# A change to a kernel

A Trainium2 kernel in Tile for eight cores. Each change is traced through the code before it is run; then its result is given, and at the end why.

## The inputs

From the reference program:

~~~python
D_MODEL = 1024
BATCH = 1
SEQ = 1024
DEPTH = 1
D_CONV = D_MODEL // 2
D_POOL = D_MODEL // 2
D_SC = D_MODEL // 2
CONV_A_K = 31
SC_K = 3
POOL_WINDOWS = (2, 4, 8, 16)
N_POOL_GROUPS = len(POOL_WINDOWS)
POOL_GROUP_DIM = D_POOL // N_POOL_GROUPS
POOL_OUT_DIM = D_MODEL // N_POOL_GROUPS
MAX_WINDOW = max(POOL_WINDOWS)
N_BRANCH = 3
PROJ_SPLITS = (D_CONV, 2 * D_CONV, 2 * D_CONV + D_POOL, 2 * D_CONV + D_POOL + D_SC,
               2 * D_CONV + D_POOL + 2 * D_SC, 2 * D_CONV + D_POOL + 3 * D_SC)
D_IN_PROJ = 2 * D_CONV + D_POOL + 3 * D_SC + N_BRANCH * D_MODEL
N_MEM = 256
XATTN_HEADS = 4
XATTN_HEAD_DIM = D_MODEL // XATTN_HEADS
MOE_GROUPS = 4
EXPERTS_PER_GROUP = 4
N_EXPERTS = MOE_GROUPS * EXPERTS_PER_GROUP
EXPERT_TOP_K = 2
D_EXPERT = D_MODEL // 4
EPS = 1e-6
kernel_name = "hybrid_gated_conv_pool_shortconv_hiermoe"
~~~

The reference program's inputs, by name, type and shape, before any split over the cores:

~~~text
x: bfloat16 [1, 1024, 1024]
mem: bfloat16 [1, 256, 1024]
norm_mix_g: bfloat16 [1, 1024]
w_in: bfloat16 [1, 1024, 6144]
conv_a_w: bfloat16 [1, 31, 512]
conv_a_b: bfloat16 [1, 512]
ln_a_g: bfloat16 [1, 512]
ln_a_b: bfloat16 [1, 512]
w_a_out: bfloat16 [1, 512, 1024]
w_pool_grp: bfloat16 [1, 4, 128, 256]
pool_scale: bfloat16 [1, 1024]
conv_c_w: bfloat16 [1, 3, 512]
w_c_out: bfloat16 [1, 512, 1024]
w_o: bfloat16 [1, 1024, 1024]
norm_x_g: bfloat16 [1, 1024]
norm_mem_g: bfloat16 [1, 1024]
w_xq: bfloat16 [1, 1024, 1024]
w_xkv: bfloat16 [1, 1024, 2048]
w_xo: bfloat16 [1, 1024, 1024]
norm_ffn_g: bfloat16 [1, 1024]
w_rg: bfloat16 [1, 1024, 4]
b_rg: bfloat16 [1, 4]
w_re: bfloat16 [1, 1024, 16]
b_re: bfloat16 [1, 16]
w_e_gate: bfloat16 [1, 16, 1024, 256]
w_e_up: bfloat16 [1, 16, 1024, 256]
w_e_down: bfloat16 [1, 16, 256, 1024]
norm_f_g: bfloat16 [1024]
~~~

## The kernel

This version passes the check below.

~~~python
from contextlib import ExitStack
from concourse import mybir, bass
AF = mybir.ActivationFunctionType
OP = mybir.AluOpType
AX = mybir.AxisListType
F32 = mybir.dt.float32
F16 = mybir.dt.float16
BF = mybir.dt.bfloat16
GROUPS = [list(range(8))]
P = 128
HALO = 32
NT = P + HALO
CAP = 48
EPS = 1e-6
QORD = (0, 2, 1, 3)
WARM0 = 9
WARM1 = 6
WARM2 = 8
WARM3 = 4
def input_shard_spec():
    return {}
def kernel(tc, ins, outs):
    nc = tc.nc
    pid = nc.sync.partition_id()
    pid_v = nc.vector.partition_id()
    V, S, G, T = nc.vector, nc.scalar, nc.gpsimd, nc.tensor
    x = ins["x"][0]
    w_in = ins["w_in"][0]
    with ExitStack() as stack:
        per = stack.enter_context(tc.sbuf_pool(name="per", bufs=1))
        wst = stack.enter_context(tc.sbuf_pool(name="wst", bufs=7))
        tmp = stack.enter_context(tc.sbuf_pool(name="tmp", bufs=2))
        pp = stack.enter_context(tc.psum_pool(name="ps", bufs=6))
        pt = stack.enter_context(tc.psum_pool(name="pt", bufs=2))
        ET = mybir.EngineType
        order = ExitStack()
        order.enter_context(tc.manual_schedule(engines={ET.PE, ET.DVE, ET.Activation, ET.Pool}))
        collectives = ExitStack()
        phase = ExitStack()
        cur_pool = [phase.enter_context(tc.sbuf_pool(name="early", bufs=1))]
        def tile(shape, dt, name, tag=None):
            return cur_pool[0].tile(shape, dt, name=name, tag=tag or name)
        def keep(shape, dt, name):
            return per.tile(shape, dt, name=name, tag=name)
        def hl(shape, name):
            return tmp.tile(shape, F16, name=name, tag="hl", bufs=6)
        def big(shape, name, dt=F32):
            return tmp.tile(shape, dt, name=name, tag="b4", bufs=5)
        def psum(shape, dt=F32):
            return pp.tile(shape, dt, name="mm", tag="mm")
        def psum_t(shape, dt=F32):
            return pt.tile(shape, dt, name="tr", tag="tr")
        def stream(shape):
            return wst.tile(shape, BF, name="wchunk", tag="wchunk")
        def load_half(t, w, c0, o0):
            nc.sync.dma_start(out=t[:, :, o0:o0 + 256], in_=w[:, c0:c0 + 256].rearrange("(k p) c -> p k c", p=P))
        def load_chunk(w, c0):
            t = stream([P, 8, 512])
            nc.sync.dma_start(out=t[:], in_=w[:, c0:c0 + 512].rearrange("(k p) c -> p k c", p=P))
            return t
        def bc(ap, n, axis):
            sh = list(ap.shape)
            sh.insert(axis, n)
            return ap.unsqueeze(axis).to_broadcast(sh)
        x_tok = tile([P, 1024], BF, "x_tok")
        nc.sync.dma_start(out=x_tok[:], in_=x[bass.ds(pid * P, P), :])
        x_hal = tile([HALO, 1024], BF, "x_hal")
        nc.sync.dma_start(out=x_hal[:], in_=x[bass.ds(((pid + 7) % 8) * P + (P - HALO), HALO), :])
        vec_at = {}
        def load_vecs(t, names, eng):
            row = 0
            for name, n in names:
                src = ins[name]
                if name == "conv_c_w":
                    src = src[0].rearrange("k (a b) -> (k a) b", b=P)
                else:
                    src = src.rearrange("o (a b) -> (o a) b", b=P)
                eng.dma_start(out=t[row:row + n, :], in_=src)
                vec_at[name] = (t, row)
                row += n
        vec_1 = keep([24, P], BF, "vec_1")
        load_vecs(vec_1, (("norm_mix_g", 8), ("conv_a_b", 4), ("conv_c_w", 12)), nc.scalar)
        vec_b = keep([124, P], BF, "vec_b")
        nc.scalar.dma_start(out=vec_b[:], in_=ins["conv_a_w"][0].rearrange("k (a b) -> (k a) b", b=P))
        wv = stream([P, 8, 512])
        wg = stream([P, 8, 512])
        for o0 in (0, 256):
            load_half(wv, w_in, o0, o0)
            load_half(wg, w_in, 512 + o0, o0)
        wu = load_chunk(w_in, 1024)
        wcx = load_chunk(w_in, 1536)
        wcc_w = load_chunk(w_in, 2560)
        mem_t = tile([P, 2, 1024], BF, "mem_t")
        nc.sync.dma_start(out=mem_t[:], in_=ins["mem"][0].rearrange("(a p) d -> p a d", p=P))
        wkv = tile([P, 8, 2, P], BF, "wkv")
        for j in range(2):
            nc.sync.dma_start(
                out=wkv[:, :, j, :],
                in_=ins["w_xkv"][0][:, bass.ds(pid * P + j * 1024, P)].rearrange("(k p) c -> p k c", p=P))
        wcb = load_chunk(w_in, 2048)
        dum = keep([P, 512], BF, "dum")
        V.memset(dum[:], 0.0)
        act0 = keep([P, 1], F32, "act0")
        S.activation(act0[:], dum[:, 0:1], AF.Tanh)
        def warm(n):
            ps = psum_t([P, 512])
            for _ in range(n):
                T.matmul(ps[:], dum[:, 0:P], dum[:], start=True, stop=True)
        idf = keep([P, P], F32, "idf")
        V.memset(idf[:], 1.0)
        G.affine_select(out=idf[:], in_=idf[:], pattern=[[-1, P]], compare_op=OP.is_equal, fill=0.0, base=0,
                        channel_multiplier=1)
        jp1 = keep([P, 16], F32, "jp1")
        G.iota(jp1[:], pattern=[[1, 16]], base=1, channel_multiplier=0, allow_small_or_imprecise_dtypes=True)
        vec_2 = keep([40, P], BF, "vec_2")
        load_vecs(vec_2, (("norm_mem_g", 8), ("pool_scale", 8), ("ln_a_g", 4), ("ln_a_b", 4), ("norm_x_g", 8),
                          ("norm_ffn_g", 8)), nc.gpsimd)
        kv = tile([P, 8, 1024], F16, "kv")
        ccx = collectives.enter_context(tc.collective(replica_groups=GROUPS, shared_outs=[kv[:]], sems=1))
        rsx = keep([P, 2], F32, "rsx")
        V.memset(rsx[:], 1.0)
        nhalf = keep([P, 2], F32, "nhalf")
        V.memset(nhalf[:], -0.5)
        ones = keep([P, P], F32, "ones")
        V.memset(ones[:], 1.0)
        mtab = keep([P, 8], F32, "mtab")
        V.memset(mtab[:], 1.0)
        V.memset(mtab[:, 0:1], 0.0)
        idb = keep([P, P], BF, "idb")
        V.tensor_copy(idb[:], idf[:])
        idh = keep([P, P], F16, "idh")
        V.tensor_copy(idh[:], idf[:])
        mask = keep([P, 1], F32, "mask")
        warm(WARM0)
        def pow_mhalf(ap):
            G.tensor_tensor(ap, ap, nhalf[:ap.shape[0], 0:ap.shape[1]], OP.pow)
        vcols = {}
        def vec_cols(t, n):
            ps = psum_t([P, n], BF)
            T.transpose(ps[:], t[:], idb[:n, :n])
            v = keep([P, n], F32, f"vcol{n}")
            V.tensor_copy(v[:], ps[:])
            vcols[id(t)] = v
        def cols(name, i, n):
            t, r = vec_at[name]
            return vcols[id(t)][:, r + i:r + i + n]
        vec_cols(vec_1, 24)
        h_hi = tile([P, 8, NT], F16, "h_hi")
        h_lo = tile([P, 8, NT], F16, "h_lo")
        sq = big([P, 1024], "sq")
        S.activation(sq[:], x_tok[:], AF.Square, accum_out=rsx[:, 0:1])
        sqh = big([P, 1024], "sqh")
        V.scalar_tensor_tensor(sqh[:HALO], x_hal[:], 1.0, x_hal[:], OP.mult, OP.mult, accum_out=rsx[:HALO, 1:2])
        V.tensor_scalar(rsx[:], rsx[:], 1.0 / 1024, EPS, OP.mult, OP.add)
        pow_mhalf(rsx[:])
        xT = keep([P, 8, P], BF, "xT")
        xps = []
        for hf in range(2):
            ps = psum([P, 4, NT], BF)
            for k in range(4):
                c = (hf * 4 + k) * P
                T.transpose(ps[:, k, HALO:NT], x_tok[:, c:c + P], idb[:])
                T.transpose(ps[:, k, 0:HALO], x_hal[:, c:c + P], idb[:HALO, :HALO])
            xps.append(ps)
        h1s = []
        def times_g(q):
            h1 = big([P, 2, NT], "h1")
            V.tensor_tensor(h1[:], xps[q // 2][:, (q % 2) * 2:(q % 2) * 2 + 2], bc(cols("norm_mix_g", q * 2, 2), NT, 2),
                            OP.mult)
            h1s.append(h1)
        V.tensor_copy(mask[:], mtab[:, bass.ds(pid_v, 1)])
        times_g(0)
        V.tensor_tensor(rsx[:, 1:2], rsx[:, 1:2], mask[:], OP.mult)
        dgx = keep([P, NT], F32, "dgx")
        V.tensor_scalar(dgx[:, HALO:], idf[:], rsx[:, 0:1], None, OP.mult)
        V.tensor_scalar(dgx[:HALO, 0:HALO], idf[:HALO, :HALO], rsx[:HALO, 1:2], None, OP.mult)
        times_g(1)
        times_g(2)
        psr = psum_t([P, NT])
        T.matmul(psr[:, HALO:], ones[:], dgx[:, HALO:], start=True, stop=True)
        T.matmul(psr[:, 0:HALO], ones[:HALO, :], dgx[:HALO, 0:HALO], start=True, stop=True)
        rb = keep([P, NT], F32, "rb")
        S.copy(rb[:], psr[:])
        for q in range(4):
            sl = slice(q * 2, q * 2 + 2)
            h1 = h1s[q]
            V.tensor_tensor(h1[:], h1[:], bc(rb[:], 2, 1), OP.mult)
            if q == 0:
                times_g(3)
            S.copy(h_hi[:, sl, :], h1[:])
            V.tensor_tensor(h_lo[:, sl, :], h1[:], h_hi[:, sl, :], OP.subtract)
        for hf in range(2):
            S.copy(xT[:, hf * 4:hf * 4 + 4, :], xps[hf][:, :, HALO:])
        def proj(out, w, c0, lo=0):
            for k in range(8):
                T.matmul(out, w[:, k, c0:c0 + P], h_hi[:, k, lo:], start=(k == 0), stop=False)
                T.matmul(out, w[:, k, c0:c0 + P], h_lo[:, k, lo:], start=False, stop=(k == 7))
        def proj_multi(pss, o, w, cs, first, lo):
            for k in range(8):
                for src in (h_hi, h_lo):
                    for ps, c in zip(pss, cs):
                        T.matmul(ps[:, o, lo:], w[:, k, c * P:c * P + P], src[:, k, lo:],
                                 start=(first and k == 0 and src is h_hi), stop=(k == 7 and src is h_lo),
                                 skip_group_check=True)
        wconv = keep([P, 124], F32, "wconv")
        imask = keep([P, 1], F32, "imask")
        V.tensor_scalar(imask[:], mask[:], -1.0, 1.0, OP.mult, OP.add)
        invc = keep([P, 4, 16], F32, "invc")
        for g, w in enumerate((2, 4, 8, 16)):
            V.tensor_scalar(invc[:, g, :], jp1[:], float(w), None, OP.min)
        V.reciprocal(invc[:], invc[:])
        for g, w in enumerate((2, 4, 8, 16)):
            V.tensor_scalar(invc[:, g, :], invc[:, g, :], -1.0 / w, imask[:], OP.add, OP.mult)
        for g, w in enumerate((2, 4, 8, 16)):
            V.tensor_scalar(invc[:, g, :], invc[:, g, :], 1.0 / w, None, OP.add)
        a_sb = tile([P, 4, NT], F32, "a_sb")
        acv = tile([P, 4, P], F32, "acv")
        def tap(c, k):
            w = wconv[:, k * 4 + c:k * 4 + c + 1]
            src = a_sb[:, c, HALO - 30 + k:HALO - 30 + k + P]
            if c < 2:
                if k == 0:
                    V.tensor_scalar(acv[:, c, :], src, w, cols("conv_a_b", c, 1), OP.mult, OP.add)
                else:
                    V.scalar_tensor_tensor(acv[:, c, :], src, w, acv[:, c, :], OP.mult, OP.add)
            elif k == 0:
                S.activation(acv[:, c, :], src, AF.Identity, scale=w, bias=cols("conv_a_b", c, 1))
            else:
                pr = tmp.tile([P, P], F32, name="cpr", tag="cpr", bufs=6)
                S.activation(pr[:], src, AF.Copy, scale=w)
                G.tensor_tensor(acv[:, c, :], acv[:, c, :], pr[:], OP.add)
        taps_v = [(c, k) for k in range(31) for c in (0, 1)]
        taps_p = [(c, k) for k in range(31) for c in (2, 3)]
        def fill(nv, np_):
            for taps, n in ((taps_p, np_), (taps_v, nv)):
                for c, k in taps[:n]:
                    tap(c, k)
                del taps[:n]
        for cp in ((0, 1), (2, 3)):
            pss = [psum([P, 2, NT]) for _ in cp]
            proj_multi(pss, 0, wv, cp, True, 2)
            proj_multi(pss, 1, wg, cp, False, 2)
            if cp[0] == 0:
                ps = psum_t([P, 124], BF)
                T.transpose(ps[:], vec_b[:], idb[:124, :124])
                V.tensor_scalar(wconv[:], ps[:], 0.5, None, OP.mult)
            else:
                fill(16, 0)
            for c, ps in zip(cp, pss):
                tg = tmp.tile([P, NT], F32, name="tg", tag="tg")
                S.activation(tg[:, 2:], ps[:, 1, 2:], AF.Tanh, scale=0.5)
                V.scalar_tensor_tensor(a_sb[:, c, 2:], tg[:, 2:], 1.0, ps[:, 0, 2:], OP.add, OP.mult)
        u = tile([P, 4, NT], F32, "u")
        PL = HALO - 16
        for g in range(0, 4, 2):
            ps = psum([P, 2, NT])
            proj(ps[:, 0, PL:], wu, g * P, PL)
            proj(ps[:, 1, PL:], wu, (g + 1) * P, PL)
            fill(8, 5)
            S.copy(u[:, g:g + 2, PL:], ps[:, :, PL:])
        vec_cols(vec_2, 40)
        rm = keep([P, 2], F32, "rm")
        for a in range(2):
            sqm = big([P, 1024], "sqm")
            S.activation(sqm[:], mem_t[:, a, :], AF.Square, accum_out=rm[:, a:a + 1])
        wcc = keep([P, 12], F32, "wcc")
        V.tensor_scalar(wcc[:], cols("conv_c_w", 0, 12), 2.0, None, OP.mult)
        cc = tile([P, 4, NT], F32, "cc")
        CL = HALO - 2
        lev = []
        for c in range(4):
            ps = psum([P, 2, NT])
            proj(ps[:, 0, CL:], wcx, c * P, CL)
            proj(ps[:, 1, CL:], wcc_w, c * P, CL)
            step = 1 << c
            cur = lev[-1] if lev else u
            nxt = tile([P, 4 - c, NT], F32, f"lev{c}")
            st = PL + 2 * step - 1
            off = 1 if lev else 0
            G.tensor_tensor(nxt[:, :, st:NT], cur[:, off:, st:NT], cur[:, off:, st - step:NT - step], OP.add)
            lev.append(nxt)
            if c == 0:
                V.tensor_scalar(rm[:], rm[:], 1.0 / 1024, EPS, OP.mult, OP.add)
                pow_mhalf(rm[:])
            fill(5, 3)
            if c == 1:
                dgm = keep([P, 2, P], F32, "dgm")
                for a in range(2):
                    V.tensor_scalar(dgm[:, a, :], idf[:], rm[:, a:a + 1], None, OP.mult)
            cx = tmp.tile([P, NT], F32, name="cx", tag="cx")
            S.copy(cx[:, CL:], ps[:, 0, CL:])
            V.tensor_tensor(cc[:, c, CL:], cx[:, CL:], ps[:, 1, CL:], OP.mult)
        m_hi = tile([P, 8, 256], F16, "m_hi")
        m_lo = tile([P, 8, 256], F16, "m_lo")
        psb = psum([P, 4, P])
        m1s = []
        def mem_lo(q4):
            sl = slice(q4 * 2, q4 * 2 + 2)
            V.tensor_tensor(m_lo[:, sl, :], m1s[q4][:], m_hi[:, sl, :], OP.subtract)
        for q4 in range(4):
            ps = psum([P, 2, 256], BF)
            for k in range(2):
                for a in range(2):
                    c = (q4 * 2 + k) * P
                    T.transpose(ps[:, k, a * P:(a + 1) * P], mem_t[:, a, c:c + P], idb[:])
            m1 = big([P, 2, 256], "m1")
            V.tensor_tensor(m1[:], ps[:], bc(cols("norm_mem_g", q4 * 2, 2), 256, 2), OP.mult)
            m1s.append(m1)
            if q4:
                mem_lo(q4 - 1)
            S.copy(m_hi[:, q4 * 2:q4 * 2 + 2, :], m1[:])
            fill(0, 3)
            proj(psb[:, q4, :], wcb, q4 * P, HALO)
        mem_lo(3)
        psr = psum_t([P, 256])
        for a in range(2):
            T.matmul(psr[:, a * P:(a + 1) * P], ones[:], dgm[:, a, :], start=True, stop=True)
        rbm = keep([P, 256], F32, "rbm")
        S.copy(rbm[:], psr[:])
        kv_my = tile([P, 1024], F16, "kv_my")
        ps = psum([P, 256])
        for k in range(8):
            T.matmul(ps[:], wkv[:, k, 0, :], m_hi[:, k, :], start=(k == 0), stop=False)
            T.matmul(ps[:], wkv[:, k, 0, :], m_lo[:, k, :], start=False, stop=(k == 7))
        fill(3, 4)
        kf = tile([P, 256], F32, "kf")
        V.tensor_tensor(kf[:], ps[:], rbm[:], OP.mult)
        S.copy(kv_my[:, 0:256], kf[:])
        V.tensor_tensor(kv_my[:, 256:512], kf[:], kv_my[:, 0:256], OP.subtract)
        ps = psum([P, 2, P])
        for a in range(2):
            for k in range(8):
                T.matmul(ps[:, a, :], m_hi[:, k, a * P:(a + 1) * P], wkv[:, k, 1, :], start=(k == 0), stop=False)
                T.matmul(ps[:, a, :], m_lo[:, k, a * P:(a + 1) * P], wkv[:, k, 1, :], start=False, stop=(k == 7))
        fill(4, 3)
        for a in range(2):
            S.activation(kv_my[:, 512 + a * P:512 + (a + 1) * P], ps[:, a, :], AF.Copy, scale=rm[:, a:a + 1])
            V.scalar_tensor_tensor(kv_my[:, 768 + a * P:768 + (a + 1) * P], ps[:, a, :], rm[:, a:a + 1],
                                   kv_my[:, 512 + a * P:512 + (a + 1) * P], OP.mult, OP.subtract)
        inc = ccx.remote_dma_broadcast_einops(kv[:], kv_my[:], remote_sem=ccx.sems[0], repeat="R p c -> S p R c")
        ccx.wait_inc(ccx.sems[0], inc, acquire=[kv[:]])
        collectives.close()
        gt = tile([P, 24, P], F32, "gt")
        ps2 = keep([P, 8], F32, "ps2")
        V.tensor_scalar(ps2[:], cols("pool_scale", 0, 8), 2.0, None, OP.mult)
        lnh = keep([P, 8], F32, "lnh")
        V.tensor_scalar(lnh[:], cols("ln_a_g", 0, 8), 0.5, None, OP.mult)
        def gate_tile(ps, wch, j):
            proj(ps[:, j, :], wch, j * P, HALO)
        def gate_evac(i, ps):
            sl = slice(i * 4, i * 4 + 4)
            S.activation(gt[:, sl, :], ps[:], AF.Tanh, scale=0.5)
            if i in (2, 3):
                b = bc(ps2[:, i * 4 - 8:i * 4 - 4], P, 2)
                V.scalar_tensor_tensor(gt[:, sl, :], gt[:, sl, :], 1.0, b, OP.add, OP.mult)
        def short_conv():
            ccv = tile([P, 4, P], F32, "ccv")
            for c in range(4):
                for k in range(3):
                    w = wcc[:, k * 4 + c:k * 4 + c + 1]
                    src = cc[:, c, CL + k:CL + k + P]
                    if k == 0:
                        V.tensor_scalar(ccv[:, c, :], src, w, None, OP.mult)
                    else:
                        V.scalar_tensor_tensor(ccv[:, c, :], src, w, ccv[:, c, :], OP.mult, OP.add)
            V.tensor_tensor(ccv[:], ccv[:], psb[:], OP.mult)
            c_hi = tile([P, 4, P], F16, "c_hi")
            c_lo = tile([P, 4, P], F16, "c_lo")
            S.copy(c_hi[:], ccv[:])
            V.tensor_tensor(c_lo[:], ccv[:], c_hi[:], OP.subtract)
            return c_hi, c_lo
        def pool_diff():
            pm = tile([P, 4, P], F32, "pm")
            for g, w in enumerate((2, 4, 8, 16)):
                V.scalar_tensor_tensor(pm[:, g, 16:], lev[g][:, 0, HALO + 16:], 1.0 / w, u[:, g, HALO + 16:],
                                       OP.mult, OP.subtract)
                V.tensor_tensor(pm[:, g, 0:16], lev[g][:, 0, HALO:HALO + 16], invc[:, g, :], OP.mult)
            V.tensor_tensor(pm[:, :, 0:16], pm[:, :, 0:16], u[:, :, HALO:HALO + 16], OP.subtract)
            p_hi = tile([P, 4, P], F16, "p_hi")
            p_lo = tile([P, 4, P], F16, "p_lo")
            S.copy(p_hi[:], pm[:])
            V.tensor_tensor(p_lo[:], pm[:], p_hi[:], OP.subtract)
            return p_hi, p_lo
        for i in (2, 3, 4, 5):
            wch = load_chunk(w_in, 3072 + i * 512)
            ps = psum([P, 4, P])
            for j in range(4):
                gate_tile(ps, wch, j)
            if i == 2:
                fill(5, 6)
            elif i == 3:
                p_hi, p_lo = pool_diff()
                fill(0, 6)
            elif i == 4:
                c_hi, c_lo = short_conv()
                fill(62, 62)
            gate_evac(i, ps)
        wp = keep([P, 4, 256], BF, "wp")
        nc.sync.dma_start(out=wp[:], in_=ins["w_pool_grp"][0].rearrange("g p c -> p g c"))
        wc = stream([P, 4, 1024])
        nc.sync.dma_start(out=wc[:], in_=ins["w_c_out"][0].rearrange("(k p) c -> p k c", p=P))
        wg0 = load_chunk(w_in, 3072)
        wg1 = load_chunk(w_in, 3072 + 512)
        wa = stream([P, 4, 1024])
        nc.sync.dma_start(out=wa[:], in_=ins["w_a_out"][0].rearrange("(k p) c -> p k c", p=P))
        mg = keep([P, 8, P], F32, "mg")
        mt = big([P, 8, P], "mt")
        for hf in range(2):
            ps = psum([P, 4, P])
            for j in range(4):
                d = hf * 4 + j
                g = d // 2
                T.matmul(ps[:, j, :], wp[:, g, (d % 2) * P:(d % 2 + 1) * P], p_hi[:, g, :], start=True, stop=False)
                T.matmul(ps[:, j, :], wp[:, g, (d % 2) * P:(d % 2 + 1) * P], p_lo[:, g, :], start=False, stop=True)
            V.tensor_tensor(mg[:, hf * 4:hf * 4 + 4, :], gt[:, 8 + hf * 4:12 + hf * 4, :], ps[:], OP.mult)
        def mm_tiles(pss, wsel, hi, lo, ks, tiles, first, last):
            for d in tiles:
                for src in (hi, lo):
                    for k in ks:
                        T.matmul(pss[d // 4][:, d % 4, :], wsel(d, k), src[:, k, :],
                                 start=(first and d % 4 == 0 and src is hi and k == ks[0]),
                                 stop=(last and src is lo and k == ks[-1]), skip_group_check=True)
        def branch_mms(wb, hi, lo, evac):
            pss = [psum([P, 4, P]) for _ in range(2)]
            for q in QORD:
                mm_tiles(pss, lambda d, k: wb[:, k, d * P:(d + 1) * P], hi, lo, range(4), (2 * q, 2 * q + 1), True, True)
                evac(q, slice(2 * q, 2 * q + 2), pss[q // 2][:, (q % 2) * 2:(q % 2) * 2 + 2, :])
        def add_branch(g0):
            def evac(q, sl, ps):
                V.scalar_tensor_tensor(mt[:, sl, :], gt[:, g0 + 2 * q:g0 + 2 * q + 2, :], 1.0, ps, OP.add, OP.mult)
                V.tensor_tensor(mg[:, sl, :], mg[:, sl, :], mt[:, sl, :], OP.add)
            return evac
        branch_mms(wc, c_hi, c_lo, add_branch(16))
        asq = big([P, 4, P], "asq")
        S.activation(asq[:], acv[:], AF.Square)
        ps = psum_t([P, 2])
        for c in range(4):
            T.matmul(ps[:, 0:1], acv[:, c, :], ones[:, 0:1], start=(c == 0), stop=(c == 3))
        for c in range(4):
            T.matmul(ps[:, 1:2], asq[:, c, :], ones[:, 0:1], start=(c == 0), stop=(c == 3))
        mv = keep([P, 2], F32, "mv")
        V.tensor_scalar(mv[:], ps[:], 1.0 / 512, None, OP.mult)
        lr = keep([P, 2], F32, "lr")
        V.tensor_tensor(lr[:, 0:1], mv[:, 0:1], mv[:, 0:1], OP.mult)
        V.tensor_tensor(lr[:, 0:1], mv[:, 1:2], lr[:, 0:1], OP.subtract)
        V.tensor_scalar(lr[:, 0:1], lr[:, 0:1], 0.0, EPS, OP.max, OP.add)
        pow_mhalf(lr[:, 0:1])
        V.tensor_tensor(lr[:, 1:2], lr[:, 0:1], mv[:, 0:1], OP.mult)
        dga = keep([P, 2, P], F32, "dga")
        for i in range(2):
            V.tensor_scalar(dga[:, i, :], idf[:], lr[:, i:i + 1], None, OP.mult)
        psg = psum([P, 4, P])
        for j in range(3):
            gate_tile(psg, wg0, j)
        ps = psum_t([P, 2, P])
        for i in range(2):
            T.matmul(ps[:, i, :], ones[:], dga[:, i, :], start=True, stop=True)
        gate_tile(psg, wg0, 3)
        gate_evac(0, psg)
        V.tensor_tensor(acv[:], acv[:], bc(ps[:, 0, :], 4, 1), OP.mult)
        V.tensor_tensor(acv[:], acv[:], bc(ps[:, 1, :], 4, 1), OP.subtract)
        ath = big([P, 4, P], "ath")
        for c in range(4):
            S.activation(ath[:, c, :], acv[:, c, :], AF.Tanh, scale=lnh[:, c:c + 1], bias=lnh[:, 4 + c:5 + c])
            V.tensor_scalar(acv[:, c, :], acv[:, c, :], cols("ln_a_g", c, 1), cols("ln_a_b", c, 1), OP.mult, OP.add)
        V.scalar_tensor_tensor(acv[:], ath[:], 1.0, acv[:], OP.add, OP.mult)
        a_hi = tile([P, 4, P], F16, "a_hi")
        a_lo = tile([P, 4, P], F16, "a_lo")
        S.copy(a_hi[:], acv[:])
        V.tensor_tensor(a_lo[:], acv[:], a_hi[:], OP.subtract)
        psg = psum([P, 4, P])
        for j in range(4):
            gate_tile(psg, wg1, j)
        gate_evac(1, psg)
        order.close()
        order.enter_context(tc.manual_schedule(engines={ET.PE}))
        def load2(w):
            return [load_chunk(w, 0), load_chunk(w, 512)]
        wo = load2(ins["w_o"][0])
        wq = load2(ins["w_xq"][0])
        wxo = load2(ins["w_xo"][0])
        wr = keep([P, 8, 20], BF, "wr")
        nc.sync.dma_start(out=wr[:, :, 0:4], in_=ins["w_rg"][0].rearrange("(k p) c -> p k c", p=P))
        nc.sync.dma_start(out=wr[:, :, 4:20], in_=ins["w_re"][0].rearrange("(k p) c -> p k c", p=P))
        br_t = keep([P, 20], BF, "br_t")
        nc.sync.dma_start(out=br_t[:, 0:4], in_=ins["b_rg"][0:1, :].to_broadcast([P, 4]))
        nc.sync.dma_start(out=br_t[:, 4:20], in_=ins["b_re"][0:1, :].to_broadcast([P, 16]))
        weg = stream([P, 2, 8, 256])
        weu = stream([P, 2, 8, 256])
        wed = stream([P, 2, 2, 1024])
        for j in range(2):
            for t, n in ((weg, "w_e_gate"), (weu, "w_e_up"), (wed, "w_e_down")):
                nc.sync.dma_start(out=t[:, j], in_=ins[n][0][bass.ds(pid + 8 * j, 1)].rearrange("o (k p) c -> p (o k) c", p=P))
        gf = keep([P, 1024], BF, "gf")
        nc.sync.dma_start(out=gf[:], in_=ins["norm_f_g"][:].unsqueeze(0).to_broadcast([P, 1024]))
        mg_hi, mg_lo = hl([P, 8, P], "mg_hi"), hl([P, 8, P], "mg_lo")
        def last_branch(q, sl, ps):
            add_branch(0)(q, sl, ps)
            S.copy(mg_hi[:, sl, :], mg[:, sl, :])
            V.tensor_tensor(mg_lo[:, sl, :], mg[:, sl, :], mg_hi[:, sl, :], OP.subtract)
        branch_mms(wa, a_hi, a_lo, last_branch)
        def mm1024(w2, hi, lo, evac, mid=None, parts=None):
            pss = [psum([P, 4, P]) for _ in range(2)]
            wsel = lambda d, k: w2[d // 4][:, k, (d % 4) * P:(d % 4 + 1) * P]
            mm_tiles(pss, wsel, hi, lo, (0, 1), range(8), True, False)
            if parts:
                parts()
            mm_tiles(pss, wsel, hi, lo, (4, 5), range(8), False, False)
            if mid:
                mid()
            for q in QORD:
                mm_tiles(pss, wsel, hi, lo, (2, 3, 6, 7), (2 * q, 2 * q + 1), False, True)
                evac(q, slice(2 * q, 2 * q + 2), pss[q // 2][:, (q % 2) * 2:(q % 2) * 2 + 2, :])
        def rms_col(sq, name, post):
            ps = psum_t([P, 1])
            for k in range(8):
                T.matmul(ps[:], sq[:, k, :], ones[:, 0:1], start=(k == 0), stop=(k == 7))
            r = keep([P, 1], F32, name)
            V.tensor_scalar(r[:], ps[:], 1.0 / 1024, EPS, OP.mult, OP.add)
            pow_mhalf(r[:])
            post(r)
        x1T = keep([P, 8, P], F32, "x1T")
        hx_hi, hx_lo = hl([P, 8, P], "hx_hi"), hl([P, 8, P], "hx_lo")
        sq1 = big([P, 8, P], "sq1")
        xg1 = big([P, 8, P], "xg1")
        def evac_x1(q, sl, ps):
            V.scalar_tensor_tensor(x1T[:, sl, :], ps, 0.25, xT[:, sl, :], OP.mult, OP.add)
            V.tensor_tensor(xg1[:, sl, :], x1T[:, sl, :], bc(cols("norm_x_g", q * 2, 2), P, 2), OP.mult)
            S.copy(hx_hi[:, sl, :], xg1[:, sl, :])
            V.tensor_tensor(hx_lo[:, sl, :], xg1[:, sl, :], hx_hi[:, sl, :], OP.subtract)
            S.activation(sq1[:, sl, :], x1T[:, sl, :], AF.Square)
        mm1024(wo, mg_hi, mg_lo, evac_x1)
        q_hi = hl([P, 8, P], "q_hi")
        q_lo = hl([P, 8, P], "q_lo")
        r1 = keep([P, 1], F32, "r1s")
        nr1 = keep([P, 1], F32, "nr1")
        def r1_post(r):
            V.tensor_scalar(r1[:], r[:], 1.0 / 16, None, OP.mult)
            V.tensor_scalar(nr1[:], r[:], -1.0 / 16, None, OP.mult)
        def evac_q(q, sl, ps):
            S.copy(q_hi[:, sl, :], ps)
            V.tensor_tensor(q_lo[:, sl, :], ps, q_hi[:, sl, :], OP.subtract)
        mm1024(wq, hx_hi, hx_lo, evac_q, mid=lambda: rms_col(sq1, "r1", r1_post))
        prob = big([P, 4, 256], "prob")
        nmx = keep([P, 4], F32, "nmx")
        den = keep([P, 4], F32, "den")
        pr = hl([P, 4, 256], "pr_hi"), hl([P, 4, 256], "pr_lo")
        pT = hl([P, 8, P], "pT_hi"), hl([P, 8, P], "pT_lo")
        o_hi, o_lo = hl([P, 8, P], "o_hi"), hl([P, 8, P], "o_lo")
        def scores(h):
            hs = slice(h, h + 1)
            ps = psum([P, 256])
            n = 0
            for qt, c0 in ((q_hi, 0), (q_hi, 256), (q_lo, 0)):
                for k in range(2):
                    r = 2 * h + k
                    T.matmul(ps[:], qt[:, r, :], kv[:, r, c0:c0 + 256], start=(n == 0), stop=(n == 5))
                    n += 1
            V.tensor_reduce(nmx[:, hs], ps[:], AX.X, OP.max)
            V.tensor_scalar(nmx[:, hs], nmx[:, hs], nr1[:], None, OP.mult)
            S.activation(prob[:, h, :], ps[:], AF.Exp, bias=nmx[:, hs], scale=r1[:], accum_out=den[:, hs])
            V.reciprocal(den[:, hs], den[:, hs])
            S.activation(pr[0][:, h, :], prob[:, h, :], AF.Copy, scale=den[:, hs])
            V.scalar_tensor_tensor(pr[1][:, h, :], prob[:, h, :], den[:, hs], pr[0][:, h, :], OP.mult, OP.subtract)
        def prob_t(h):
            for t in range(2):
                ph = psum_t([P, 2, P], F16)
                for a in range(2):
                    T.transpose(ph[:, a, :], pr[t][:, h, a * P:(a + 1) * P], idh[:])
                if t == 0:
                    V.tensor_copy(pT[t][:, 2 * h:2 * h + 2, :], ph[:])
                else:
                    S.copy(pT[t][:, 2 * h:2 * h + 2, :], ph[:])
        def pv(h):
            ps = psum([P, 2, P])
            first = True
            for t, c0 in ((0, 512), (0, 768), (1, 512)):
                for j in range(2):
                    for a in range(2):
                        T.matmul(ps[:, j, :], kv[:, 2 * h + j, c0 + a * P:c0 + (a + 1) * P], pT[t][:, 2 * h + a, :],
                                 start=first, stop=(t == 1 and a == 1), skip_group_check=True)
                        first = False
            sl = slice(2 * h, 2 * h + 2)
            S.copy(o_hi[:, sl, :], ps[:])
            V.tensor_tensor(o_lo[:, sl, :], ps[:], o_hi[:, sl, :], OP.subtract)
        for h in QORD:
            scores(h)
        prob_t(0)
        prob_t(2)
        pv(0)
        prob_t(1)
        pv(2)
        prob_t(3)
        pv(1)
        grw = keep([P, 8, 20], F32, "grw")
        V.tensor_tensor(grw[:], wr[:], bc(cols("norm_ffn_g", 0, 8), 20, 2), OP.mult)
        utri = keep([P, P], BF, "utri")
        V.memset(utri[:], 1.0)
        G.affine_select(out=utri[:], in_=utri[:], pattern=[[1, P]], compare_op=OP.is_ge, fill=0.0, base=0,
                        channel_multiplier=-1)
        slot_i = keep([P, CAP], F32, "slot_i")
        G.iota(slot_i[:], pattern=[[1, CAP]], base=1, channel_multiplier=0, allow_small_or_imprecise_dtypes=True)
        x2T = keep([P, 8, P], F32, "x2T")
        xg2 = hl([P, 8, P], "xg2")
        sq2 = big([P, 8, P], "sq2")
        def evac_x2(q, sl, ps):
            V.tensor_tensor(x2T[:, sl, :], ps, x1T[:, sl, :], OP.add)
            S.activation(sq2[:, sl, :], x2T[:, sl, :], AF.Square)
            V.tensor_tensor(xg2[:, sl, :], x2T[:, sl, :], bc(cols("norm_ffn_g", q * 2, 2), P, 2), OP.mult)
        mm1024(wxo, o_hi, o_lo, evac_x2, parts=lambda: pv(3))
        phase.close()
        late = ExitStack()
        cur_pool[0] = late.enter_context(tc.sbuf_pool(name="late", bufs=1, reuse_waits="tile"))
        x2h = tile([P, 8, P], F16, "x2h")
        G.tensor_copy(x2h[:], x2T[:])
        psl = psum([P, 20])
        for k in range(8):
            T.matmul(psl[:], x2T[:, k, :], grw[:, k, :], start=(k == 0), stop=(k == 7))
        r2 = keep([P, 1], F32, "r2s")
        rms_col(sq2, "r2", lambda r: V.tensor_copy(r2[:], r[:]))
        pstt = psum_t([P, 8, P], F16)
        for k in range(8):
            T.transpose(pstt[:, k, :], xg2[:, k, :], idh[:])
        t_tok = tile([P, 8, P], BF, "t_tok")
        S.activation(t_tok[:], pstt[:], AF.Copy, scale=r2[:])
        warm(WARM1)
        lg = tile([P, 20], F32, "lg")
        V.scalar_tensor_tensor(lg[:], psl[:], r2[:], br_t[:], OP.mult, OP.add)
        gmx = tile([P, 1], F32, "gmx")
        V.tensor_reduce(gmx[:], lg[:, 0:4], AX.X, OP.max)
        gpen = tile([P, 4], F32, "gpen")
        V.tensor_scalar(gpen[:], lg[:, 0:4], gmx[:], -1.0e30, OP.is_lt, OP.mult)
        le = tile([P, 16], F32, "le")
        V.tensor_tensor(le[:].rearrange("p (g e) -> p g e", g=4), lg[:, 4:20].rearrange("p (g e) -> p g e", g=4),
                        bc(gpen[:], 4, 2), OP.add)
        top = tile([P, 8], F32, "top")
        V.max(top[:], le[:])
        sel = tile([P, 16], BF, "sel")
        V.tensor_scalar(sel[:], le[:], top[:, 1:2], None, OP.is_ge)
        ps = psum([P, 16])
        T.matmul(ps[:], utri[:], sel[:], start=True, stop=True)
        rk = tile([P, 2, 8], F32, "rk")
        V.tensor_tensor(rk[:].rearrange("p a b -> p (a b)"), ps[:], sel[:], OP.mult)
        perm = tile([P, 2, 8, 64], BF, "perm")
        G.memset(perm[:, :, :, CAP:64], 0.0)
        xsj = [tile([P, 8, 8, CAP], BF, f"xs{j}") for j in range(2)]
        xrj = [tile([P, 8, 8, CAP], BF, f"xr{j}") for j in range(2)]
        with tc.collective(replica_groups=GROUPS, shared_outs=[t[:] for t in xrj], sems=2) as ccx:
            incs = []
            for j in range(2):
                V.tensor_tensor(perm[:, j, :, 0:CAP], bc(slot_i[:], 8, 1), bc(rk[:, j, :], CAP, 2), OP.is_equal)
                for k in range(8):
                    ps = psum([P, 8, CAP])
                    T.matmul(ps[:], t_tok[:, k, :], perm[:, j, :, 0:CAP], start=True, stop=True)
                    if k % 2:
                        S.copy(xsj[j][:, :, k, :], ps[:])
                    else:
                        V.tensor_copy(xsj[j][:, :, k, :], ps[:])
                incs.append(ccx.remote_dma_broadcast_einops(
                    xrj[j][:].rearrange("p r k c -> p r (k c)"), xsj[j][:].rearrange("p r k c -> p r (k c)"),
                    remote_sem=ccx.sems[j], rearrange="R p S f -> S p R f"))
            for j in range(2):
                ccx.wait_inc(ccx.sems[j], incs[j], acquire=[xrj[j][:]], expected_ns=4000)
        ngm = tile([P, 2], F32, "ngm")
        V.tensor_scalar(ngm[:, 0:1], gmx[:], -1.0, None, OP.mult)
        V.tensor_scalar(ngm[:, 1:2], top[:, 0:1], -1.0, None, OP.mult)
        gex = tile([P, 4], F32, "gex")
        gsm = tile([P, 1], F32, "gsm")
        S.activation(gex[:], lg[:, 0:4], AF.Exp, bias=ngm[:, 0:1], accum_out=gsm[:])
        e2 = tile([P, 1], F32, "e2")
        S.activation(e2[:], top[:, 1:2], AF.Exp, bias=ngm[:, 1:2])
        ee = tile([P, 16], F32, "ee")
        S.activation(ee[:], le[:], AF.Exp, bias=ngm[:, 1:2])
        V.scalar_tensor_tensor(e2[:], e2[:], 1.0, gsm[:], OP.add, OP.mult)
        V.reciprocal(e2[:], e2[:])
        gate = tile([P, 2, 8], F32, "gate")
        gv = gate[:].rearrange("p a b -> p (a b)")
        V.scalar_tensor_tensor(gv, ee[:], e2[:], sel[:], OP.mult, OP.mult)
        V.tensor_scalar(gv, gv, 0.5, None, OP.mult)
        pg = tile([P, 8, 2, 64], BF, "pg")
        for j in range(2):
            G.tensor_tensor(pg[:, :, j, :], perm[:, j], bc(gate[:, j, :], 64, 2), OP.mult)
        wT = tile([P, 8, P], BF, "wT")
        warm(WARM2)
        ps = psum_t([P, 8, P], BF)
        for r in range(8):
            T.transpose(ps[:, r, :], pg[:, r].rearrange("p j c -> p (j c)"), idb[:])
        V.tensor_copy(wT[:], ps[:])
        aT = tile([P, 2, 2, 8, 64], BF, "aT")
        G.memset(aT[:], 0.0)
        for j in range(2):
            for f in range(2):
                pg_ = psum([P, 8, CAP])
                pu_ = psum([P, 8, CAP])
                for w, o in ((weg, pg_), (weu, pu_)):
                    for k in range(8):
                        T.matmul(o[:], w[:, j, k, f * P:(f + 1) * P], xrj[j][:, :, k, :], start=(k == 0), stop=(k == 7))
                th = tmp.tile([P, 8, CAP], F32, name="th", tag="th")
                S.activation(th[:], pg_[:], AF.Tanh, scale=0.5)
                V.scalar_tensor_tensor(th[:], th[:], 1.0, pg_[:], OP.add, OP.mult)
                V.tensor_tensor(aT[:, j, f, :, 0:CAP], th[:], pu_[:], OP.mult)
        ND = 4
        DW = 1024 // ND
        y2 = [tile([P, 2, 8, DW], BF, f"y{i}", f"y_fa{i}") for i in range(2)]
        yq = [y2[i // 2][:, i % 2] for i in range(ND)]
        yr = [tile([P, 8, DW], BF, f"yr{i}") for i in range(ND)]
        n = 0
        with tc.collective(replica_groups=GROUPS, shared_outs=[t[:] for t in yr], sems=ND) as ccx:
            incs = []
            for i in range(ND):
                for r in range(0, 8, 2):
                    ps = psum([P, 2, DW])
                    for rr in range(2):
                        for f in range(2):
                            for j in range(2):
                                T.matmul(ps[64 * j:64 * j + 64, rr, :], aT[:, j, f, r + rr, :],
                                         wed[:, j, f, i * DW:(i + 1) * DW], start=(f == 0), stop=(f == 1))
                    if n % 2:
                        S.copy(yq[i][:, r:r + 2], ps[:])
                    else:
                        V.tensor_copy(yq[i][:, r:r + 2], ps[:])
                    n += 1
                incs.append(ccx.remote_dma_broadcast_einops(
                    yr[i][:], yq[i], remote_sem=ccx.sems[i], rearrange="R p S d -> S p R d"))
            for i in range(ND):
                ccx.wait_inc(ccx.sems[i], incs[i], acquire=[yr[i][:]], expected_ns=2000)
        pso = []
        ssf = tile([P, ND], F32, "ssf")
        for i in range(ND):
            ps = psum([P, DW])
            for j in range(DW // P):
                T.matmul(ps[:, j * P:(j + 1) * P], x2h[:, i * (DW // P) + j, :], idh[:], start=(j == 0), stop=False,
                         skip_group_check=True)
            pso.append(ps)
            if i == 0:
                warm(WARM3)
        for i in range(ND):
            ps = pso[i]
            for r in range(8):
                T.matmul(ps[:], wT[:, r, :], yr[i][:, r, :], start=False, stop=(r == 7), skip_group_check=True)
            sqf = big([P, DW], "sqf")
            S.activation(sqf[:], ps[:], AF.Square, accum_out=ssf[:, i:i + 1])
        rf = tile([P, 1], F32, "rf")
        V.tensor_reduce(rf[:], ssf[:], AX.X, OP.add)
        V.tensor_scalar(rf[:], rf[:], 1.0 / 1024, EPS, OP.mult, OP.add)
        pow_mhalf(rf[:])
        fin = [tile([P, 512], BF, f"fin{hf}") for hf in range(2)]
        fa = [tile([P, 8, 512], BF, f"fa{hf}", f"y_fa{hf}") for hf in range(2)]
        with tc.collective(replica_groups=GROUPS, shared_outs=[t[:] for t in fa], sems=2) as ccx:
            incs = []
            for hf in range(2):
                for i in range(2):
                    d0 = i * DW
                    V.scalar_tensor_tensor(fin[hf][:, d0:d0 + DW], pso[hf * 2 + i][:], rf[:],
                                           gf[:, hf * 512 + d0:hf * 512 + d0 + DW], OP.mult, OP.mult)
                incs.append(ccx.remote_dma_broadcast_einops(
                    fa[hf][:], fin[hf][:], remote_sem=ccx.sems[hf], repeat="R p d -> S p R d"))
            for hf in range(2):
                ccx.wait_inc(ccx.sems[hf], incs[hf], acquire=[fa[hf][:]])
        ov = outs[0][0].rearrange("(r p) d -> p r d", p=P)
        nc.sync.dma_start(out=ov[:, :, 0:512], in_=fa[0][:])
        nc.scalar.dma_start(out=ov[:, :, 512:1024], in_=fa[1][:])
        late.close()
        order.close()
~~~

## The check

Each version is built for the chip and then run in the instruction-level simulator with its race detector on. The run must end, and the outputs must be finite and agree with the reference within bounds. A version can fail by a data race, a semaphore race, a deadlock, NaN or inf, wrong values, a read of memory that it has not written, or a refusal by the build. The simulator fills memory that was never written with NaN and refuses most reads of bytes that still belong to an earlier tile. Tile gives a tile its slot at its first write; tiles of one tag take their slots in the order in which the code first writes them, while other ready work may be reordered; a deadlock over slots is found when the kernel is built. The race detector takes semaphore waits and drains, with what follows from them, as order. Queue order serves between TensorE's matmuls and transposes, except in the row-tile case below; on another engine it does not order a compute instruction's write after an earlier compute instruction's read, whatever the distance. It also counts as data races, when nothing orders them, two engines on one PSUM bank and 32-partition quadrant, reads included; two matmuls from different row tiles of one tiling mode into one bank and quadrant; and two Pool instructions in which different Q7 cores both read or both write the same 16 partitions, the cores being counted from each operand's start partition. A wait on an engine's compute instruction covers its earlier compute instructions. Most reads of SBUF or PSUM bytes last written under another tensor's name are refused, padding included.

## Change 1, to the kernel above

~~~diff
--- before.py
+++ after.py
@@ -1,5 +1,6 @@
 from contextlib import ExitStack
 from concourse import mybir, bass
+from concourse.replica_groups import get_cc_xor_peer_info
 AF = mybir.ActivationFunctionType
 OP = mybir.AluOpType
 AX = mybir.AxisListType
@@ -745,20 +746,30 @@
         V.tensor_scalar(rf[:], rf[:], 1.0 / 1024, EPS, OP.mult, OP.add)
         pow_mhalf(rf[:])
         fin = [tile([P, 512], BF, f"fin{hf}") for hf in range(2)]
-        fa = [tile([P, 8, 512], BF, f"fa{hf}", f"y_fa{hf}") for hf in range(2)]
+        fa = [tile([P, 7, 512], BF, f"fa{hf}", f"y_fa{hf}") for hf in range(2)]
+        ov = outs[0][0].rearrange("(r p) d -> p r d", p=P)
         with tc.collective(replica_groups=GROUPS, shared_outs=[t[:] for t in fa], sems=2) as ccx:
-            incs = []
             for hf in range(2):
                 for i in range(2):
                     d0 = i * DW
                     V.scalar_tensor_tensor(fin[hf][:, d0:d0 + DW], pso[hf * 2 + i][:], rf[:],
                                            gf[:, hf * 512 + d0:hf * 512 + d0 + DW], OP.mult, OP.mult)
-                incs.append(ccx.remote_dma_broadcast_einops(
-                    fa[hf][:], fin[hf][:], remote_sem=ccx.sems[hf], repeat="R p d -> S p R d"))
-            for hf in range(2):
-                ccx.wait_inc(ccx.sems[hf], incs[hf], acquire=[fa[hf][:]])
-        ov = outs[0][0].rearrange("(r p) d -> p r d", p=P)
-        nc.sync.dma_start(out=ov[:, :, 0:512], in_=fa[0][:])
-        nc.scalar.dma_start(out=ov[:, :, 512:1024], in_=fa[1][:])
+            for arm in tc.SwitchCoreId([ET.Pool]):
+                rank = arm.logical % 8
+                if rank:
+                    to = get_cc_xor_peer_info(arm.logical, rank, node_id_4=arm.node_id_4)
+                    for hf in range(2):
+                        ccx.remote_dma(fa[hf][:, rank - 1, :], fin[hf][:], remote_sem=ccx.sems[hf], pid=to.peer_pid,
+                                       routing_id=to.peer_routing_id, dma_engine_mask=to.peer_dma_mask)
+                else:
+                    ccx.wait_entry_barrier(synchronizes=[t[:] for t in fa])
+                    inc = sum(get_cc_xor_peer_info(arm.logical + r, r, node_id_4=arm.node_id_4).peer_dma_mask.bit_count()
+                              for r in range(1, 8))
+                    for hf in range(2):
+                        ccx.wait_inc(ccx.sems[hf], inc, acquire=[fa[hf][:]])
+        for hf, eng in enumerate((nc.sync, nc.scalar)):
+            ds = slice(hf * 512, hf * 512 + 512)
+            eng.dma_start(out=ov[:, 0, ds], in_=fin[hf][:])
+            eng.dma_start(out=ov[:, 1:8, ds], in_=fa[hf][:])
         late.close()
         order.close()
~~~

### Trace

1. The diff, in order.
   - Import: adds `get_cc_xor_peer_info`. No buffer is touched.
   - `fa`: goes from `[P, 8, 512]` to `[P, 7, 512]` BF under the same tags `y_fa0` and `y_fa1`, in pool "late".
   - `ov`: its definition moves up unchanged.
   - The two `remote_dma_broadcast_einops` calls and the list `incs` go.
   - A `tc.SwitchCoreId([ET.Pool])` appears. Arms with `rank` nonzero issue two `ccx.remote_dma` from `fin[hf]` to `fa[hf][:, rank - 1, :]`. The arm with rank 0 calls `wait_entry_barrier` and two `wait_inc`.
   - Output: two DMAs become four, two on `nc.sync` and two on `nc.scalar`. `ov[:, 0, ds]` comes from `fin[hf]` and `ov[:, 1:8, ds]` from `fa[hf]`.

2. Space. `fa[hf]` needs 7 * 512 * 2 = 7168 bytes per partition. `y2[i]` of the same tag is `[P, 2, 8, 256]` BF, 2 * 8 * 256 * 2 = 8192 bytes. A tag is sized to its largest tile, so each slot stays 8192 bytes and nothing grows.

3. Destination indices. Rank 1 writes `fa[hf][:, 0, :]`, rank 4 writes `fa[hf][:, 3, :]`, rank 7 writes `fa[hf][:, 6, :]`. On core 0, `ov[:, 1:8, ds]` takes the seven rows in order, so row block r holds core r's tokens. Core 0 owns tokens 0 to 127 through `x[bass.ds(pid * P, P), :]`, so `ov[:, 0, ds]` from its own `fin` is right there. Shapes agree: `[P, 512]` against `[P, 512]`, and `[P, 7, 512]` against `[P, 7, 512]`. Core 0's result is placed correctly.

4. Who is the peer? `get_cc_xor_peer_info(arm.logical, rank, ...)` names, by its name, the peer at logical XOR rank. For logical 1 that is 1 ^ 1 = 0, for 5 it is 5 ^ 5 = 0, for 7 it is 7 ^ 7 = 0. Every sender targets core 0 and nothing targets cores 1 to 7.

5. Semaphore count at core 0. Could `inc` differ from what arrives? The sum runs r = 1 to 7 over `get_cc_xor_peer_info(arm.logical + r, r, ...)`, with `arm.logical` 0, giving the arguments (1, 1), (4, 4), (7, 7). Those are the senders' own calls, and the mask whose bits are counted is the one passed as `dma_engine_mask`. Each half has its own semaphore, `ccx.sems[0]` and `ccx.sems[1]`, and each gets one DMA from each of seven senders. The Trainium skill's DMA page says each participating engine's last descriptor posts a strongly ordered +1 and only the full count means that the data landed. The sum over all seven is that full count, and as each half has its own semaphore, an early half cannot satisfy the other half's wait.

6. Entry of core 0's slot. Could a sender overwrite `y0` on core 0 while core 0 still sends from it? `fa` takes the `y_fa` slots after `y2`. The collective declares both `fa` tiles in `shared_outs`, and the rank 0 arm names them in `wait_entry_barrier(synchronizes=[t[:] for t in fa])`. The senders' side of that handshake is inside `remote_dma`, whose lines are left out. The printed lines show no missing handshake, so nothing is charged here.

7. Reads of `fin`. On each core `fin[hf]` is written by two Vector instructions, columns 0:256 and 256:512, before the send and before the output DMA. Pool sends it and a DMA queue also reads it, both only reads. The operand is SBUF bf16, which a DMA may access, and the PSUM operand `pso` is still read by Vector alone. This closes on the data dependency that Tile tracks.

8. The bytes of `fa` on cores 1 to 7. The output loop stands outside the `for arm` loop, so all eight cores run `eng.dma_start(out=ov[:, 1:8, ds], in_=fa[hf][:])`. Who writes `fa` on core 3? Its own arm writes `fa[hf][:, 2, :]` at the peer, which step 4 gives as core 0. Cores 1, 2 and 4 to 7 also write core 0. No local instruction writes `fa`. The removed broadcast, `repeat="R p d -> S p R d"`, was the only writer of these bytes on core 3.

9. Which bytes lie there? The slot of `y_fa0` on core 3 was filled by `S.copy(yq[i][:, r:r + 2], ps[:])` and `V.tensor_copy(...)` for i = 0 and 1, r = 0 to 6, all 8192 bytes under the name `y0`. For `y_fa1` it is i = 2 and 3, under `y1`. The DMA on core 3 then reads 7168 of those bytes as `fa0`, and as `fa1` on the scalar queue. The check refuses most reads of bytes last written under another tensor's name.

10. Could the waits cover this? The removed `wait_inc(..., acquire=[fa[hf][:]])` ran on all eight cores. The new ones are only in the `else` arm, so cores 1 to 7 neither acquire nor receive. An acquire would order a read but would not put data there. The semaphores at cores 1 to 7 receive no increments, and no core waits for one there, so no hang follows.

11. Second consequence. Were the read allowed, core 3's output block 0 would hold tokens 384 to 511 and blocks 1 to 7 would hold expert partial sums. Whether an output other than core 0's is compared is not shown. The refused read needs no comparison.

12. Weighing. Core 0's gather holds up: indices, counts and row placement agree. On the other seven cores the DMA of `fa[hf][:]` reads slots last written as `y0` and `y1`, on every schedule, before any comparison of values. Wrong values would come only after that. The forecast is a refused read of another tile's data. The remaining doubt is how strictly non-root cores are tracked.

Verdict before the run: it reads memory that it has not written, or goes out of bounds (chance of passing: 22 in 100).

### Result

The version read memory that it had not written, or went out of bounds.

~~~text
concourse.bass_interp.WorkerFailure: Worker process crashed during simulation: 2 (exit code 1), 3 (exit code 1), 5 (exit code 1), 6 (exit code 1)
Worker 2 raised RuntimeError: Attempt to read data for sbuf tensor fa1_2887 (id: 247) accessed memory that's potentially conflicting with
- y1_2647 (line 43, id: 233)
(The other workers' errors are in this exception's `raised`, and on stderr.)
~~~

## Trying a fix

Steps 8 and 9 found it: fa1_2887 (id 247) is read outside the switch on a core that receives nothing, over bytes last written as y1_2647 (id 233). The read of fa0 has the same fault. Both reads belong in the rank 0 arm, on Pool.

~~~diff
--- before.py
+++ after.py
@@ -768,8 +768,9 @@
                     for hf in range(2):
                         ccx.wait_inc(ccx.sems[hf], inc, acquire=[fa[hf][:]])
+                    for hf in range(2):
+                        G.dma_start(out=ov[:, 1:8, hf * 512:hf * 512 + 512], in_=fa[hf][:])
         for hf, eng in enumerate((nc.sync, nc.scalar)):
             ds = slice(hf * 512, hf * 512 + 512)
             eng.dma_start(out=ov[:, 0, ds], in_=fin[hf][:])
-            eng.dma_start(out=ov[:, 1:8, ds], in_=fa[hf][:])
         late.close()
         order.close()
~~~

Only core 0 now reads fa0 and fa1, and each read waits for that arm's announced count. Pool is the engine of the switch, and no buffer grows. Output blocks 1 to 7 stay unwritten on cores 1 to 7, so the version fails if their outputs are compared. The handshake inside remote_dma is the other risk, since the first fault may have hidden a race or deadlock there. Chance of passing: 64 in 100.

The patched version passed the check.

The run confirms that confining the reads of `fa` to the rank 0 arm clears the refusal, and that neither the Pool stores nor the handshake fails; the patched version was not run on a chip. The patch cures the fault and keeps the gather, but gives up the split of these stores over `nc.sync` and `nc.scalar`. The store of `ov[:, 0, ds]` still runs on all cores; on cores 1 to 7 it puts their own tokens in block 0.

## Why change 1 failed

The deciding rule is the check's: most reads of SBUF or PSUM bytes last written under another tensor's name are refused, and a DMA's read of `fa` is among them. Before the change, the broadcast with `repeat="R p d -> S p R d"` filled all eight rows of `fa` on every core. On a chip (not run) the DMA would copy stale `y` bytes on cores 1 to 7; core 0's result is untouched, so likely only the checker objects.

The trace in hindsight. Steps 8 and 9 decided it, and their byte counts hold.

Step 10 is false in "The semaphores at cores 1 to 7 receive no increments, and no core waits for one there": the join pads the other arms up to the largest announced total, and a dependent after the join waits for that. The padding is why nothing hangs. The step's "neither acquire" falls with it: in the failing version the store after the join also waits for the padded count on cores 1 to 7, though that wait puts no data in `fa`.

Step 7 is false in "the PSUM operand `pso` is still read by Vector alone": `S.activation(sqf[:], ps[:], AF.Square, ...)` reads the same tiles on the Scalar engine. Those reads come before `rf`, which the `fin` instructions need, so the result does not turn on it.

Step 4 rested on a function's name, step 6 on left-out lines. The first result settles step 12's doubt about non-root cores: workers 2, 3, 5 and 6 failed. Step 11's question is answered by the pass: in the patched version core 3's block 0 still holds tokens 384 to 511 and its blocks 1 to 7 are never stored, so the check does not hold that core's output to the reference.

To carry over. When an all-core broadcast becomes a gather to one core, check every later read of the receive buffer that still runs on all cores: on the others, find who writes those bytes under that name.
